# Reordering the mixer's unit schedule and widening the stretch where TensorE keeps program order

A Trainium2 kernel in Tile, reviewed for correctness before it was run.

## The reference

~~~python
import math
import jax, jax.numpy as jnp
from jax import lax
import numpy as np
D_MODEL = 1024
BATCH = 1
SEQ = 256
DEPTH = 2
D_FF = 2816
CONV_K = 4
SSM_EXPAND = 2
SSM_INNER = SSM_EXPAND * D_MODEL
SSM_HEAD_DIM = 64
SSM_HEADS = SSM_INNER // SSM_HEAD_DIM
SSM_GROUPS = 4
SSM_STATE = 128
SSM_CONV_DIM = SSM_INNER + 2 * SSM_GROUPS * SSM_STATE
SSM_CHUNK = 128
DN_HEADS = 8
DN_HEAD_K = 128
DN_HEAD_V = 128
DN_K_DIM = DN_HEADS * DN_HEAD_K
DN_V_DIM = DN_HEADS * DN_HEAD_V
DN_CONV_DIM = 2 * DN_K_DIM + DN_V_DIM
DN_CHUNK = 64
IN_SPLIT_SIZES = (SSM_INNER, SSM_CONV_DIM, SSM_HEADS,
                  DN_CONV_DIM, DN_V_DIM, DN_HEADS, DN_HEADS,
                  D_MODEL, D_MODEL)
IN_DIM = sum(IN_SPLIT_SIZES)
EPS = 1e-6
kernel_name = "hybrid_ssd_gdn_macaron_trunk"
def rms_norm(x, w):
    xf = x.astype(jnp.float32)
    y = xf * lax.rsqrt(jnp.mean(xf * xf, axis=-1, keepdims=True) + EPS)
    return (y * w.astype(jnp.float32)).astype(x.dtype)
def l2_norm(x):
    xf = x.astype(jnp.float32)
    return xf * lax.rsqrt(jnp.sum(xf * xf, axis=-1, keepdims=True) + EPS)
def swiglu(x, w_in, w_out):
    gate, up = jnp.split(x @ w_in, 2, axis=-1)
    return (jax.nn.silu(gate) * up) @ w_out
def causal_depthwise_conv(x, w, bias=None):
    K, C = w.shape
    y = lax.conv_general_dilated(
        x, w[:, None, :].astype(x.dtype), window_strides=(1,), padding=[(K - 1, 0)],
        dimension_numbers=("NWC", "WIO", "NWC"), feature_group_count=C)
    if bias is not None:
        y = y + bias.astype(x.dtype)
    return y
def ssd_chunked(x, dt, a, Bm, Cm):
    b, S, H, P = x.shape
    G, N = Bm.shape[2], Bm.shape[3]
    hg = H // G
    L = SSM_CHUNK
    nc = S // L
    f32 = jnp.float32
    xdt = (x.astype(f32) * dt[..., None]).reshape(b, nc, L, G, hg, P)
    log_a = (dt * a).reshape(b, nc, L, G, hg)
    Bc = Bm.astype(f32).reshape(b, nc, L, G, N)
    Cc = Cm.astype(f32).reshape(b, nc, L, G, N)
    a_cum = jnp.cumsum(log_a, axis=2)
    causal = jnp.tril(jnp.ones((L, L), dtype=bool))[None, None, :, :, None, None]
    seg = a_cum[:, :, :, None] - a_cum[:, :, None, :]
    decay = jnp.where(causal, jnp.exp(jnp.where(causal, seg, 0.0)), 0.0)
    cb = jnp.einsum("bclgn,bcsgn->bclsg", Cc, Bc)
    y_diag = jnp.einsum("bclsg,bclsgh,bcsghp->bclghp", cb, decay, xdt)
    decay_to_end = jnp.exp(a_cum[:, :, -1:] - a_cum)
    chunk_states = jnp.einsum("bclgn,bclgh,bclghp->bcghpn", Bc, decay_to_end, xdt)
    chunk_decay = jnp.exp(a_cum[:, :, -1])
    def step(state, inp):
        cs, cd = inp
        return state * cd[..., None, None] + cs, state
    s0 = jnp.zeros((b, G, hg, P, N), f32)
    _, states_in = lax.scan(step, s0, (jnp.moveaxis(chunk_states, 1, 0), jnp.moveaxis(chunk_decay, 1, 0)))
    states_in = jnp.moveaxis(states_in, 0, 1)
    y_off = jnp.einsum("bclgn,bcghpn,bclgh->bclghp", Cc, states_in, jnp.exp(a_cum))
    return (y_diag + y_off).reshape(b, S, H, P)
def gated_delta_rule_chunked(q, k, v, g, beta):
    b, S, H, dk = q.shape
    dv = v.shape[-1]
    C = DN_CHUNK
    n = S // C
    f32 = jnp.float32
    def chunks(t):
        return jnp.moveaxis(t.astype(f32).reshape(b, n, C, *t.shape[2:]), 2, 3)
    q, k, v, g, beta = (chunks(t) for t in (q, k, v, g, beta))
    G = jnp.cumsum(g, axis=-1)
    incl = jnp.tril(jnp.ones((C, C), dtype=bool))
    strict = jnp.tril(jnp.ones((C, C), dtype=bool), -1)
    diff = G[..., :, None] - G[..., None, :]
    decay = jnp.where(incl, jnp.exp(jnp.where(incl, diff, 0.0)), 0.0)
    kb = k * beta[..., None]
    M = jnp.where(strict, jnp.einsum("bnhid,bnhjd->bnhij", kb, k) * decay, 0.0)
    eye = jnp.eye(C, dtype=f32)
    rhs = jnp.concatenate([v * beta[..., None], kb * jnp.exp(G)[..., None]], axis=-1)
    sol = lax.linalg.triangular_solve(eye + M, rhs, left_side=True, lower=True, unit_diagonal=True)
    u, w = sol[..., :dv], sol[..., dv:]
    a_qk = jnp.einsum("bnhid,bnhjd->bnhij", q, k) * decay
    q_dec = q * jnp.exp(G)[..., None]
    g_last = G[..., -1]
    k_dec = k * jnp.exp(g_last[..., None] - G)[..., None]
    def step(state, inp):
        q_c, a_c, u_c, w_c, k_c, gl = inp
        v_new = u_c - jnp.einsum("bhck,bhkv->bhcv", w_c, state)
        o = jnp.einsum("bhck,bhkv->bhcv", q_c, state) + jnp.einsum("bhij,bhjv->bhiv", a_c, v_new)
        state = state * jnp.exp(gl)[..., None, None] + jnp.einsum("bhck,bhcv->bhkv", k_c, v_new)
        return state, o
    xs = tuple(jnp.moveaxis(t, 1, 0) for t in (q_dec, a_qk, u, w, k_dec, g_last))
    s0 = jnp.zeros((b, H, dk, dv), f32)
    _, o = lax.scan(step, s0, xs)
    o = jnp.moveaxis(jnp.moveaxis(o, 0, 1), 2, 3)
    return o.reshape(b, S, H, dv)
def mamba2_branch(z, xbc, dt_raw, conv_w, conv_b, dt_bias, a_log, d_skip, norm_w):
    b, S, _ = xbc.shape
    f32 = jnp.float32
    xbc = jax.nn.silu(causal_depthwise_conv(xbc, conv_w, conv_b))
    xs, Bm, Cm = jnp.split(xbc, [SSM_INNER, SSM_INNER + SSM_GROUPS * SSM_STATE], axis=-1)
    xs = xs.reshape(b, S, SSM_HEADS, SSM_HEAD_DIM)
    Bm = Bm.reshape(b, S, SSM_GROUPS, SSM_STATE)
    Cm = Cm.reshape(b, S, SSM_GROUPS, SSM_STATE)
    dt = jax.nn.softplus(dt_raw.astype(f32) + dt_bias.astype(f32))
    a = -jnp.exp(a_log.astype(f32))
    y = ssd_chunked(xs, dt, a, Bm, Cm) + xs.astype(f32) * d_skip.astype(f32)[:, None]
    yg = (y.reshape(b, S, SSM_INNER) * jax.nn.silu(z.astype(f32))).reshape(b, S, SSM_GROUPS, -1)
    yg = yg * lax.rsqrt(jnp.mean(yg * yg, axis=-1, keepdims=True) + EPS)
    return (yg.reshape(b, S, SSM_INNER) * norm_w.astype(f32)).astype(z.dtype)
def deltanet_branch(qkv, z, b_raw, a_raw, conv_w, dt_bias, a_log, norm_w):
    b, S, _ = qkv.shape
    f32 = jnp.float32
    qkv = jax.nn.silu(causal_depthwise_conv(qkv, conv_w))
    q, k, v = jnp.split(qkv, [DN_K_DIM, 2 * DN_K_DIM], axis=-1)
    q = l2_norm(q.reshape(b, S, DN_HEADS, DN_HEAD_K)) * (DN_HEAD_K ** -0.5)
    k = l2_norm(k.reshape(b, S, DN_HEADS, DN_HEAD_K))
    v = v.reshape(b, S, DN_HEADS, DN_HEAD_V)
    beta = jax.nn.sigmoid(b_raw.astype(f32))
    g = -jnp.exp(a_log.astype(f32)) * jax.nn.softplus(a_raw.astype(f32) + dt_bias.astype(f32))
    o = gated_delta_rule_chunked(q, k, v, g, beta)
    o = o * lax.rsqrt(jnp.mean(o * o, axis=-1, keepdims=True) + EPS) * norm_w.astype(f32)
    o = o * jax.nn.silu(z.astype(f32).reshape(b, S, DN_HEADS, DN_HEAD_V))
    return o.reshape(b, S, DN_V_DIM).astype(z.dtype)
def setup_inputs(seed: int = 0) -> dict:
    key = jax.random.key(seed)
    k = jax.random.split(key, 23)
    f32 = jnp.float32
    def dense(kk, shape, fan_in):
        return jax.random.normal(kk, shape, f32) * fan_in ** -0.5
    def gain(kk, shape):
        return 1.0 + 0.02 * jax.random.normal(kk, shape, f32)
    def dt_bias(kk, shape):
        u = jax.random.uniform(kk, shape, f32)
        dt = jnp.exp(u * (math.log(0.1) - math.log(1e-3)) + math.log(1e-3))
        return dt + jnp.log(-jnp.expm1(-dt))
    def a_log(kk, shape):
        return jnp.log(jax.random.uniform(kk, shape, f32, 1.0, 16.0))
    L = DEPTH
    return {
        "x": jax.random.normal(k[0], (BATCH, SEQ, D_MODEL), f32),
        "ffn1_norm": gain(k[1], (L, D_MODEL)),
        "ffn1_w_in": dense(k[2], (L, D_MODEL, 2 * D_FF), D_MODEL),
        "ffn1_w_out": dense(k[3], (L, D_FF, D_MODEL), D_FF),
        "mix_norm": gain(k[4], (L, D_MODEL)),
        "w_in": dense(k[5], (L, D_MODEL, IN_DIM), D_MODEL),
        "ssm_conv_w": dense(k[6], (L, CONV_K, SSM_CONV_DIM), CONV_K),
        "ssm_conv_b": 0.02 * jax.random.normal(k[7], (L, SSM_CONV_DIM), f32),
        "ssm_dt_bias": dt_bias(k[8], (L, SSM_HEADS)),
        "ssm_a_log": a_log(k[9], (L, SSM_HEADS)),
        "ssm_d": 1.0 + 0.1 * jax.random.normal(k[10], (L, SSM_HEADS), f32),
        "ssm_norm": gain(k[11], (L, SSM_INNER)),
        "ssm_w_branch": dense(k[12], (L, SSM_INNER, D_MODEL), SSM_INNER),
        "dn_conv_w": dense(k[13], (L, CONV_K, DN_CONV_DIM), CONV_K),
        "dn_dt_bias": dt_bias(k[14], (L, DN_HEADS)),
        "dn_a_log": a_log(k[15], (L, DN_HEADS)),
        "dn_norm": gain(k[16], (L, DN_HEAD_V)),
        "dn_w_branch": dense(k[17], (L, DN_V_DIM, D_MODEL), DN_V_DIM),
        "w_out": dense(k[18], (L, D_MODEL, D_MODEL), D_MODEL),
        "ffn2_norm": gain(k[19], (L, D_MODEL)),
        "ffn2_w_in": dense(k[20], (L, D_MODEL, 2 * D_FF), D_MODEL),
        "ffn2_w_out": dense(k[21], (L, D_FF, D_MODEL), D_FF),
        "final_norm": gain(k[22], (D_MODEL,)),
    }
def reference(x, ffn1_norm, ffn1_w_in, ffn1_w_out, mix_norm, w_in, ssm_conv_w, ssm_conv_b,
              ssm_dt_bias, ssm_a_log, ssm_d, ssm_norm, ssm_w_branch, dn_conv_w, dn_dt_bias,
              dn_a_log, dn_norm, dn_w_branch, w_out, ffn2_norm, ffn2_w_in, ffn2_w_out, final_norm):
    split_points = [int(p) for p in np.cumsum(IN_SPLIT_SIZES)[:-1]]
    h = x
    for l in range(DEPTH):
        h = h + 0.5 * swiglu(rms_norm(h, ffn1_norm[l]), ffn1_w_in[l], ffn1_w_out[l])
        u = rms_norm(h, mix_norm[l])
        (z_s, xbc, dt_s, qkv, z_d, b_d, a_d, gate_s, gate_d) = jnp.split(u @ w_in[l], split_points, axis=-1)
        y_s = mamba2_branch(z_s, xbc, dt_s, ssm_conv_w[l], ssm_conv_b[l], ssm_dt_bias[l],
                            ssm_a_log[l], ssm_d[l], ssm_norm[l])
        y_d = deltanet_branch(qkv, z_d, b_d, a_d, dn_conv_w[l], dn_dt_bias[l],
                              dn_a_log[l], dn_norm[l])
        merged = (jax.nn.sigmoid(gate_s) * (y_s @ ssm_w_branch[l])
                  + jax.nn.sigmoid(gate_d) * (y_d @ dn_w_branch[l]))
        h = h + merged @ w_out[l]
        h = h + 0.5 * swiglu(rms_norm(h, ffn2_norm[l]), ffn2_w_in[l], ffn2_w_out[l])
    return rms_norm(h, final_norm)
_drawn_inputs = setup_inputs
def setup_inputs(seed=0):
    import zlib
    import numpy as np
    out = dict(_drawn_inputs(seed))
    spreads = {}
    factors = {'ffn1_norm': 3.879,
     'ssm_conv_b': 2.948,
     'ssm_norm': 17.561,
     'dn_norm': 29.208,
     'ffn2_norm': 5.748,
     'final_norm': 7.957}
    for name, (base, spread) in spreads.items():
        noise = np.random.default_rng([zlib.crc32(name.encode()), seed]).standard_normal(out[name].shape)
        drawn = base * np.exp(spread * noise) if base else spread * noise
        out[name] = __import__('jax').numpy.asarray(drawn.astype(out[name].dtype))
    for name, factor in factors.items():
        out[name] = (out[name] * factor).astype(out[name].dtype)
    return out
~~~

## The kernel before

This version passed the check below.

Parts that the change does not touch are left out, as marked.

~~~python
from contextlib import ExitStack
import concourse.bass as bass
import concourse.tile as tile
from concourse import mybir
from concourse._compat import with_exitstack
F32 = mybir.dt.float32
F32R = mybir.dt.float32r
I32 = mybir.dt.int32
AF = mybir.ActivationFunctionType
ALU = mybir.AluOpType
AX = mybir.AxisListType
PSUM = bass.MemoryType.PSUM
DRAM = bass.MemoryType.DRAM
P = 128
D = 1024
S = 256
DEPTH = 2
FF = 2816
EPS = 1e-6
KT = D // P
FC = FF // 256
GS = 4
LPW = 48 * 5 + 16 + 1
RPW = 112
CW = 7 * P
PRI = 400
NRAW = 5
NSPL = 5
START = 2
PLACES = 6 * [40]
TURN = (17, 19)
FFN = "f" + 8 * "c" + "A" + 4 * "c" + "A" + 4 * "c" + "A" + 2 * "c" + "A" + 2 * "c" + "BdBBBddddd"
PAIRS = [(1, 2), (3, 4), (5, 6), (7, 8)]
DIRECT = [0, 1, 18, 19, 20, 21]
ORDER = """
z20 s z10 z11 s z21 s M k1 k0 q1 k2 k3 q3 KO K10 q2 K32 I q0 I v0 QO Q32 v1 V0 Q01 v2 V1 v3 V2 z30 I
z31:6 I z31 I V3 I b3:8 R b3 R d0:8 R d0 b2:4 R b2 R d1 R b0 R b1:10 R b1 d2:10 R d2 x00:10 R x00 x01:4 R x01 d3 R
P g100 g101 D0 S0 x10 T0 D1 x11 g110 g111 S1 x20 T1 o x21 N D2 y S2 D3 x30 x31 T2 g000 g010 g001 S3 g011 T3
""".split()
KEPT = ("k1", "g100")
@with_exitstack
def trunk_kernel(ctx, tc, x, wst, wsm, norms, lpar, rpar, cst, out):
    nc = tc.nc
    V, A, G = nc.vector, nc.scalar, nc.gpsimd
    class Ordered:
        kept = False
        def matmul(self, *args, **kw):
            return self.put(nc.tensor.matmul(*args, **kw))
        def transpose(self, *args, **kw):
            return self.put(nc.tensor.transpose(*args, **kw))
        def put(self, ins):
            if self.kept:
                tc.keep_in_program_order(ins)
            return ins
    PE = Ordered()
    cpool = ctx.enter_context(tc.tile_pool(name="cpool", bufs=1))
    wpool = ctx.enter_context(tc.tile_pool(name="wpool", bufs=1))
    slots = ctx.enter_context(tc.tile_pool(name="slots", bufs=1))
    s2 = ctx.enter_context(tc.tile_pool(name="s2", bufs=9))
    sm = ctx.enter_context(tc.tile_pool(name="sm", bufs=1))
    accp = ctx.enter_context(tc.tile_pool(name="accp", bufs=4, space=PSUM))
    trp = ctx.enter_context(tc.tile_pool(name="trp", bufs=4, space=PSUM))
    dram = ctx.enter_context(tc.tile_pool(name="dram", bufs=2, space=DRAM))
    def act(o, i, func=AF.Copy, **kw):
        return A.activation(out=o, in_=i, func=func, **kw)
    def tt(o, a, b, op):
        return V.tensor_tensor(out=o, in0=a, in1=b, op=op)
    def stt(o, a, s, b, op0, op1):
        return V.scalar_tensor_tensor(out=o, in0=a, scalar=s, in1=b, op0=op0, op1=op1)
    def ts(o, a, s1, op0, sc2=None, op1=None):
        if op1 is None:
            return V.tensor_scalar(out=o, in0=a, scalar1=s1, scalar2=None, op0=op0)
        return V.tensor_scalar(out=o, in0=a, scalar1=s1, scalar2=sc2, op0=op0, op1=op1)
    def f(ap):
        return ap.bitcast(F32)
    def tmp2(name):
        return s2.tile([P, 512], F32, tag="s2", name=name)
    def trb(name):
        return trp.tile([P, 512], F32, tag="tr", name=name)
    def accb(name):
        return accp.tile([P, 512], F32, tag="acc", name=name)
    def small(shape, name, bufs=2):
        return sm.tile(shape, F32, tag=name, name=name, bufs=bufs)
    n_dram = 2 * wst.shape[0]
    mix = (n_dram - 2 * DEPTH * (4 * FC + 22)) // DEPTH
    plan, stream = [], []
    def plan_plain(j, n):
        for i in range(j, j + n):
            stream.append(("w", i))
            plan.append(("d", [len(stream) - 1], len(stream)))
        return j + n
    def plan_ffn(j):
        o, j2, held = j + 4 * FC, j + 4 * FC + 22, []
        for kind in FFN:
            if kind in "fc":
                j = plan_plain(j, 4 if kind == "f" else 2)
            elif kind == "d":
                o = plan_plain(o, 1)
            elif kind == "A":
                y = len(stream)
                stream.extend([("y", o), ("w", o + 1), ("w", o + 2)])
                plan.append(("q0", (y, y, y + 1), y + 2))
                plan.append(("q1", (y, y + 1, y + 2), y + 3))
                plan.append(("q2", (y + 1, y, y + 2), y + 3))
                plan.append(("q3", (y, o + 3), y + 3))
                held.append((y, o + 2))
                o += 4
            else:
                y, b22 = held.pop(0)
                stream.append(("w", b22))
                plan.append(("q4", (len(stream) - 1,), len(stream)))
                stream.append(("w", b22 + 1))
                plan.append(("q5", (len(stream) - 1,), len(stream)))
                plan.append(("q6", (y,), len(stream)))
        return j2
    j0 = 0
    for _ in range(DEPTH):
        j0 = plan_ffn(plan_plain(plan_ffn(j0), mix))
    assert j0 == n_dram
    n_raw = len(stream)
    limit = []
    for _, _, need in plan:
        m, room = need, NRAW
        while m < n_raw:
            room -= stream[m][0] == "w"
            if not room:
                break
            m += 1
        limit.append(m)
    n_forms = len(plan)
    state = {"loaded": 0, "prepped": 0, "taken": 0, "last": None, "hold": False, "behind": {}, "late": {}, "first": 0, "turns": {}, "first_chunk": False, "cap": n_forms}
    raws, halves = {}, {}
    def tile_of(i):
        return wst[i // 2, :, (i % 2) * 1024 :][:, 0:1024]
    def add_to(r, i):
        G.dma_start(out=r[:], in_=tile_of(i), accum_op=ALU.add)
    def load(j):
        kind, i = stream[j][:2]
        if kind == "+":
            add_to(raws[stream[j][2]], i)
            return
        if kind == "y":
            r = slots.tile([P, 1024], F32, tag=f"y{state['first']}", name="wsum")
            state["first"] = (state["first"] + 1) % 4
        else:
            r = wpool.tile([P, 1024], F32, tag="wraw", name="wraw", bufs=NRAW)
        with ExitStack() as behind:
            if kind != "w":
                behind.enter_context(tc.issue_after(state["last"].ins))
            state["last"] = nc.sync.dma_start(r[:], tile_of(i))
        raws[j] = r
    def prep(i):
        kind, js, _ = plan[i]
        hi = wpool.tile([P, 1024], F32R, tag="whi", name="whi", bufs=NSPL)
        lo = wpool.tile([P, 1024], F32R, tag="wlo", name="wlo", bufs=NSPL)
        r = raws[js[0]]
        with ExitStack() as behind:
            for ins in state["behind"].pop(i, ()):
                behind.enter_context(tc.issue_after(ins))
            state["whi"] = act(hi[:], r[:])
            if kind in ("q1", "q2"):
                to, by = (raws[k][:] for k in js[1:])
                tt(to, to, by, ALU.add)
            if i in state["late"]:
                behind.enter_context(tc.issue_after(state["late"].pop(i).ins))
            tt(lo[:], r[:], f(hi[:]), ALU.subtract)
        if kind == "q0":
            tt(r[:], r[:], raws[js[2]][:], ALU.add)
        elif kind == "q3":
            add_to(r, js[1])
        for k in {"q0": (), "q1": (), "q2": js[::2], "q3": ()}.get(kind, (js[0],)):
            raws.pop(k)
        halves[i] = (hi, lo)
    def ahead(key, n, fn):
        while state[key] < n:
            fn(state[key])
            state[key] += 1
    def take():
        j = state["taken"]
        state["taken"] = j + 1
# ... lines 181 to 185 left out
    def norm_vec(i):
        nw = cpool.tile([P, D], F32, tag="nw", name="nw")
# ... lines 188 to 190 left out
    h = cpool.tile([P, 2, D], F32, name="h")
    cs = cpool.tile([P, CW], F32, name="cs")
    row = slots.tile([1, D], F32, tag="y0", name="row")
# ... lines 194 to 203 left out
    U = cs[:, P : 2 * P]
    UU = cs[:, P : 3 * P]
    LIMN = cs[:, 3 * P : 3 * P + 64]
    LIMT = cs[:, 3 * P + 64 : 4 * P]
    SEL = [cs[:, 4 * P : 5 * P], cs[:, 5 * P : 6 * P]]
    LAST = cs[:, 6 * P : 7 * P]
    mhalf = cpool.tile([P, 1], F32, name="mhalf")
    V.memset(mhalf[:], -0.5)
    one = cpool.tile([1, P], F32, name="one")
# ... lines 213 to 216 left out
    Y = [cpool.tile([P, 512], F32, name=f"Y{i}") for i in range(2)]
    uW = cpool.tile([P, KT * 2 * S + 64], F32R, name="uW")
# ... lines 219 to 266 left out
    def norm_in(nw, add):
        place_input()
        for t in range(2):
# ... lines 270 to 278 left out
            if t == 0:
                state["hold"] = False
                with tc.issue_after(ins.ins):
                    ahead("prepped", n + 2, prep)
# ... lines 283 to 289 left out
    def mm3(ps, lh, ll, rh, rl, start, stop):
        PE.matmul(ps, lh, rh, start=start, stop=False)
        PE.matmul(ps, lh, rl, start=False, stop=False)
        return PE.matmul(ps, ll, rh, start=False, stop=stop)
    def mm3w(ps, wh, wl, mh, ml, start, stop, cut=False):
        PE.matmul(ps, wh, mh, start=start, stop=False)
        if cut:
            PE.matmul(ps[:, :P], wh, ml[:, :P], start=False, stop=False)
            PE.matmul(ps[:, P:], wh, ml[:, P:], start=False, stop=False)
        else:
            PE.matmul(ps, wh, ml, start=False, stop=False)
        PE.matmul(ps, wl, mh, start=False, stop=stop)
    def tok_chunk(ps, ks):
        for _ in tok_steps(ps, ks):
            pass
    def tok_steps(ps, ks):
        ws = [(k, take()) for k in ks[::2]]
        first, state["first_chunk"] = state["first_chunk"], False
        order = [(t, k0, w) for t in range(2) for k0, w in ws]
        if first:
            order.sort(key=lambda o: o[1])
        i = 0
        for t, k0, (wh, wl) in order:
            three = []
            for k in range(2):
                uh, ul = (u[:, k0 + k, t * P : (t + 1) * P] for u in (uTh, uTl))
                high, low = (w[:, k * 512 : (k + 1) * 512] for w in (wh, wl))
                three.append([(uh, high), (uh, low), (ul, high)])
            if t == 0 and len(ws) == 4 and k0 == (0 if first else KT - 2):
                three = [[m[j] for m in three] for j in ((0, 1, 2) if first else (0, 2, 1))]
            three = sum(three, [])
            for j, (st, mv) in enumerate(three):
                ins = PE.matmul(ps[t][:], st, mv, start=k0 == 0 and j == 0, stop=k0 == KT - 2 and j == 5)
                if i in state["turns"]:
                    turn, n = state["turns"].pop(i)
# ... lines 325 to 330 left out
                if i % 2 == 0:
                    yield
    def chan_steps(ps, cut=False):
        ws = [take(), take()]
        for a in range(2):
            for q in range(2):
                wh, wl = ws[q]
                for k in range(4):
# ... lines 339 to 350 left out
                    yield
    def chan_chunk(ps, cut=False):
        for _ in chan_steps(ps, cut):
            pass
    def out_chunks(ps, stat, ks, last, group=1, split=False, first=None):
        for g0 in range(0, len(ks), group):
            kk = ks[g0 : g0 + group]
# ... lines 358 to 420 left out
    def close_blocks(po, stat, sums, pb, nw):
        direct, joined, n = list(DIRECT), join(pb), 0
        rest = FFN[FFN.rindex("c") + 1 :]
        for kind in rest[: len(rest) - NSPL]:
# ... lines 425 to 432 left out
            ]
            block_products(todo, n == 0, False)
            n += 1
            if n % 2 == 0:
                next(joined)
        state["hold"] = True
        if nw is None:
            po.append(trb("tail"))
        out_chunks(po, stat, direct, direct[-1], group=NSPL, split=nw is None, first=False)
        return residual(po, nw)
    def ffn(nxt):
        gh = [slots.tile([P, 8, S], F32R, tag=t_, name="gh") for t_ in ("sA", "sB", "sC")]
        gl = [slots.tile([P, 8, S], F32R, tag=t_, name="gl") for t_ in ("sD", "sE", "sF")]
        bsa = slots.tile([P, 2, 2, 3, P], F32R, tag="sG", name="bsa")
        bsb = slots.tile([P, 16, P], F32R, tag="sH", name="bsb")
        bsc = slots.tile([P, 4, 2, P], F32R, tag="sI", name="bsc")
        bsd = s2.tile([P, 2, 2, P], F32R, tag="s2", name="bsd")
# ... lines 450 to 458 left out
        def block_sums(p, g2):
# ... lines 460 to 473 left out
            tt(l1, s4, f(h1), ALU.subtract)
        def split(k0, bv):
            oh = gh[k0 // 8][:, k0 % 8 : k0 % 8 + 2, :]
            ol = gl[k0 // 8][:, k0 % 8 : k0 % 8 + 2, :]
            act(oh, bv)
            tt(ol, bv, f(oh), ALU.subtract)
# ... lines 480 to 484 left out
        for t in range(2):
# ... lines 486 to 488 left out
            gt.append(sg[:, 256:512])
        todo, pb, n, cut = FFN[1:], {}, 0, False
        for c in range(FC - 1):
            g2 = tmp2("g2")
            for a in range(2):
                ps = accb("fc")
                chan_chunk(ps, cut or (c, a) == (1, 0))
                cut = False
                sg = s2.tile([P, S], F32, tag="ca", name="sg", bufs=2)
                act(sg[:], ps[:, 0:S], AF.Silu)
# ... lines 499 to 523 left out
    def mixer(l, nxt):
        with tc.issue_after(state["last"].ins):
            wsr = slots.tile([P, KT, 48], F32, tag="y3", name="wsr")
            nc.sync.dma_start(wsr[:], wsm[l])
            rp = cpool.tile([P, RPW], F32, tag="rp", name="rp")
            nc.sync.dma_start(rp[:], rpar[l].partition_broadcast(P))
            lp = cpool.tile([P, LPW], F32, tag="lp", name="lp")
# ... lines 531 to 545 left out
        def z_unit(g, part):
            if part != 1:
                yz[g] = slots.tile([P, 2, 512], F32, tag=f"y{g}", name="yz")
            return tok_unit(("z", g), part, lambda t, ps: act(yz[g][:, t, :], ps[:], AF.Silu))
        def conv(ps, ti, dest, bias):
            cp = lp[:, 5 * ti : 5 * ti + 5]
            ca = s2.tile([P, S], F32, tag="ca", name="ca", bufs=2)
# ... lines 553 to 561 left out
        wsc = cpool.tile([P, KT, 2, 48], F32R, tag="wsc", name="wsc")
# ... lines 563 to 570 left out
        rows = sm.tile([40, 2, P], F32, tag="rows", name="rows", bufs=1)
        rdram = dram.tile([40, S], F32, tag="rdram", name="rdram")
        gbt = []
        def scalars():
            psm = trb("psm")
            for kt in range(KT):
                both = wsc[:, kt].rearrange("p o c -> p (o c)")
                if kt < KT - 1:
                    PE.matmul(psm[0:96, 0:S], both, uTh[:, kt, :], start=kt == 0, stop=False)
                PE.matmul(psm[0:48, 0:S], wsc[:, kt, 0], uTl[:, kt, :], start=False, stop=False)
                if kt == KT - 1:
                    PE.matmul(psm[0:96, 0:S], both, uTh[:, kt, :], start=False, stop=True)
            smT = s2.tile([96, S], F32, tag="s2", name="smT")
            act(smT[:], psm[0:96, 0:S])
# ... lines 585 to 592 left out
            scr = s2.tile([P, 5, 2, 40], F32, tag="s2", name="scr")
# ... lines 594 to 636 left out
        kP = slots.tile([P, 4, 4, 2, 64], F32, tag="sA", name="kP")
        qP = slots.tile([P, 4, 4, 2, 64], F32, tag="sB", name="qP")
        Q = slots.tile([P, 16, P], F32, tag="sC", name="Q")
        AT = slots.tile([P, 16, P], F32, tag="sD", name="AT")
        T = slots.tile([P, 16, P], F32, tag="sE", name="T")
        TT = slots.tile([P, 16, P], F32, tag="sF", name="TT")
# ... lines 643 to 645 left out
        dT = slots.tile([P, 16, 64], F32, tag="sI", name="dT")
        dN = slots.tile([P, 16, 64], F32, tag="y3", name="dN")
        kd = slots.tile([P, 3, 4, P], F32, tag="sG", name="kd")
        vb = slots.tile([P, 4, 4, P], F32, tag="sH", name="vb")
# ... lines 650 to 657 left out
        def masks():
            for hp in range(4):
                gb = s2.tile([P, 2, 4, 64], F32, tag="s2", name="gb")
# ... lines 661 to 712 left out
        def k_unit(hp):
            ps = accb("kk")
            yield from chan_steps(ps, hp == 1)
            for a in range(2):
                conv(ps[:, a * S : (a + 1) * S], 2 * hp + a, kP[:, hp, :, a, :], False)
        def k_rest(hp):
            ktb, nb = turned(kP, hp)
# ... lines 720 to 724 left out
            kk = s2.tile([P, 4, 64], F32, tag="s2", name="kk")
# ... lines 726 to 734 left out
        def q_unit(hp):
            ps = accb("qq")
            yield from chan_steps(ps)
            for a in range(2):
                conv(ps[:, a * S : (a + 1) * S], 8 + 2 * hp + a, qP[:, hp, :, a, :], False)
        def q_rest(hp):
            _, nb = turned(qP, hp)
# ... lines 742 to 750 left out
        def v_unit(hp):
            ps = accb("vv")
            yield from chan_steps(ps, hp == 2)
            vPs[hp] = vP = s2.tile([P, 4, 2, 64], F32, tag="s2", name="vP")
            for a in range(2):
                conv(ps[:, a * S : (a + 1) * S], 16 + 2 * hp + a, vP[:, :, a, :], False)
        def v_rest(hp):
            vtb = trb("vtb")
# ... lines 759 to 762 left out
        def invert():
            dq1 = dram.tile([P, 16, 16], F32, tag="dq1", name="dq1")
            dq2 = dram.tile([P, 2, 16, 16], F32, tag="dq2", name="dq2")
# ... lines 766 to 768 left out
            X = s2.tile([P, 16, 16], F32, tag="s2", name="X")
            X2 = s2.tile([P, 2, 16, 16], F32, tag="s2", name="X2")
# ... lines 771 to 821 left out
        def recur():
            St = slots.tile([P, 2, 4, P], F32, tag="sI", name="St")
# ... lines 824 to 898 left out
        def bcm(i):
            if "BC" not in late:
                late["BC"] = slots.tile([P, 8, S], F32, tag="sC", name="BC")
            return bc_unit(i, late["BC"])
        def zdm(i):
            if "zdT" not in late:
                late["zdT"] = slots.tile([P, 8, S], F32, tag="sE", name="zdT")
            return zd_unit(i)
        def ssd_pre():
            BT, CT = late["BC"][:, 0:4], late["BC"][:, 4:8]
            cbt = slots.tile([P, 3 * GS, P], F32, tag="sF", name="cbt")
# ... lines 910 to 925 left out
        def decay(g):
            dc = slots.tile([P, 8, 2, P], F32, tag=("sA", "sB")[g % 2], name="dc")
# ... lines 928 to 941 left out
        def xs_unit(g, i):
            if i == 0:
                xsT[g] = slots.tile([P, 4, S], F32, tag=("sG", "sI")[g % 2], name="xsT")
# ... lines 945 to 951 left out
        def ssd(g):
# ... lines 953 to 959 left out
            for t in range(2):
                xb_ = trb("xsb")
                for k in range(4):
                    PE.transpose(xb_[:, k * P : (k + 1) * P], xsT[g][:, k, t * P : (t + 1) * P], ident)
                d1 = tmp2("xD")
                d2 = tmp2("xdt")
                tt(v8(d1[:]), v8(xb_[:]), bc8(dsk[:, hs]), ALU.mult)
                tt(v8(d2[:]), v8(xb_[:]), bc8(sp[:, t, hs]), ALU.mult)
                xd.append(d1)
                xt.append(d2)
            xe = tmp2("xe")
            tt(v8(xe[:]), v8(xt[0][:]), bc8(dE[:, hs]), ALU.mult)
            yield
            for t in range(2):
                yb = trb("ydb")
                for hh in range(8):
                    for r in (0, 64):
                        PE.matmul(
                            yb[r : r + 64, hh * 64 : (hh + 1) * 64], dc[:, hh, t, r : r + 64],
                            xt[t][:, hh * 64 : (hh + 1) * 64], start=True, stop=True,
                        )
                tt(xd[t][:], xd[t][:], yb[:], ALU.add)
            yob = trb("yob")
            PE.matmul(yob[:], late["cbx"][:, g, :], xe[:], start=True, stop=True)
            yo = tmp2("yo")
            tt(v8(yo[:]), v8(yob[:]), bc8(eA[:, hs]), ALU.mult)
            tt(xd[1][:], xd[1][:], yo[:], ALU.add)
            ss = small([P, 2], "sss")
            for t in range(2):
                yv = yz[g][:, t, :]
                tt(yv, yv, xd[t][:], ALU.mult)
                jk = tmp2("jk")
                act(jk[:], yv, AF.Square, accum_out=ss[:, t : t + 1])
            ts(ss[:], ss[:], 1.0 / 512.0, ALU.mult, EPS, ALU.add)
            rr = small([P, 2], "srr")
            rsqrt(rr[:], ss[:], [P, 2])
            for t in range(2):
                yv = yz[g][:, t, :]
                act(yv, yv, scale=rr[:, t : t + 1])
            yield
        tg = {}
        def gate(s_, n, part):
            if s_ not in tg:
                tg[s_] = slots.tile([P, 2, D], F32, tag=("sA", "sD")[s_], name="tg")
            v = tg[s_][:, :, n * 512 : (n + 1) * 512]
            return tok_unit(("g", s_, n), part, lambda t, ps: act(v[:, t, :], ps[:], AF.Tanh, scale=0.5))
        brT = {}
        def dn_T(hp):
            bank = trb("oT")
            bv = bank[:].rearrange("p (a c i) -> p a c i", a=2, c=4)
            for c in range(4):
                PE.transpose(bv[:, :, c, :], vb[:, c, hp, :], ident)
            og = tmp2("og")
            stt(og[:], bank[:], dnw, late["zdT"][:, 2 * hp : 2 * hp + 2, :].rearrange("p h t -> p (h t)"), ALU.mult, ALU.mult)
            oh = s2.tile([P, 2, S], F32R, tag="s2", name="bh")
            ol = s2.tile([P, 2, S], F32R, tag="s2", name="bl")
            act(oh[:].rearrange("p a t -> p (a t)"), og[:])
            tt(ol[:].rearrange("p a t -> p (a t)"), og[:], f(oh[:]).rearrange("p a t -> p (a t)"), ALU.subtract)
            brT[("d", hp)] = (oh, ol)
        def ss_T(j):
            bank = trb("yT")
            g, k0 = j // 2, (j % 2) * 2
            for k in range(2):
                for t in range(2):
                    c0 = (k0 + k) * P
                    PE.transpose(bank[:, k * S + t * P : k * S + (t + 1) * P], yz[g][:, t, c0 : c0 + P], ident)
            oh = s2.tile([P, 2, S], F32R, tag="s2", name="bh")
            ol = s2.tile([P, 2, S], F32R, tag="s2", name="bl")
            for k in range(2):
                w = snw[:, 2 * j + k : 2 * j + k + 1]
                act(oh[:, k], bank[:, k * S : (k + 1) * S], scale=w)
                stt(ol[:, k], bank[:, k * S : (k + 1) * S], w, f(oh[:, k]), ALU.mult, ALU.subtract)
            brT[("s", j)] = (oh, ol)
        def branch(kind, n, mk, tail=1):
            ps = [[accb("b"), accb("b")] for _ in range(2)]
            held = {}
            def stat(k, t):
                oh, ol = held[k // 2]
                return oh[:, k % 2, t * P : (t + 1) * P], ol[:, k % 2, t * P : (t + 1) * P]
            made = 1
            for j0 in list(range(n - tail)) + [n - tail]:
                js = range(j0, j0 + (tail if j0 == n - tail else 1))
                while made < min(js[-1] + 2, n):
                    mk(made)
                    made += 1
                for j in js:
                    held[j] = brT.pop((kind, j))
                out_chunks(ps, stat, [2 * j + i for j in js for i in range(2)], 2 * n - 1, group=2 * len(js))
            return ps
        def dn_branch():
            ps = branch("d", 4, dn_T)
            m = tg[1]
            for t in range(2):
                for n in range(2):
                    sl = slice(n * 512, (n + 1) * 512)
                    stt(m[:, t, sl], m[:, t, sl], 1.0, ps[t][n][:], ALU.add, ALU.mult)
        sc, inv, rc = scalars(), invert(), recur()
        units = {"z": z_unit, "k": k_unit, "q": q_unit, "v": v_unit, "b": bcm, "d": zdm, "x": xs_unit, "g": gate}
        rests = {"K": k_rest, "Q": q_rest, "V": v_rest}
        running, heads = {}, {}
        def step(name):
            name, _, count = name.partition(":")
            kind, arg = name[0], name[1:]
            num = [int(c) for c in arg if c.isdigit()]
            if kind in units:
                if name not in running:
                    running[name] = units[kind](*num)
                for _ in range(int(count or 99)):
                    next(running[name], None)
            elif name == "KO":
                own_k()
            elif name == "QO":
                own_q()
            elif kind in rests:
                for hp in num:
                    rests[kind](hp)
            elif kind == "s":
                next(sc, None)
            elif kind == "M":
                masks()
            elif kind == "I":
                next(inv, None)
            elif kind == "R":
                next(rc, None)
            elif kind == "P":
                drain(ssd_pre())
            elif kind == "D":
                decay(*num)
            elif kind == "S":
                heads[num[0]] = ssd(*num)
                next(heads[num[0]])
            elif kind == "T":
                drain(heads[num[0]])
            elif kind == "o":
                dn_T(0)
            elif kind == "y":
                ss_T(0)
            elif kind == "N":
                dn_branch()
        for name in ORDER:
            if name in KEPT:
                PE.kept = not PE.kept
            step(name)
        m = tg[1]
        ps = branch("s", 8, ss_T)
        mh = slots.tile([P, KT, S], F32R, tag="sE", name="mh")
        ml = slots.tile([P, KT, S], F32R, tag="sH", name="ml")
        def merge(t):
            for n in range(2):
                sl = slice(n * 512, (n + 1) * 512)
                mt = tmp2("mt")
                stt(mt[:], tg[0][:, t, sl], 1.0, ps[t][n][:], ALU.add, ALU.mult)
                tt(m[:, t, sl], m[:, t, sl], mt[:], ALU.add)
                bank = trb("mT")
                for k in range(4):
                    PE.transpose(bank[:, k * P : (k + 1) * P], m[:, t, n * 512 + k * P : n * 512 + (k + 1) * P], ident)
                oh = mh[:, 4 * n : 4 * n + 4, t * P : (t + 1) * P]
                ol = ml[:, 4 * n : 4 * n + 4, t * P : (t + 1) * P]
                bv = bank[:].rearrange("p (k t) -> p k t", k=4)
                act(oh, bv)
                tt(ol, bv, f(oh), ALU.subtract)
        for t in range(2):
            with tc.high_priority(offset=PRI):
                merge(t)
        po = [[accb("o"), accb("o")] for _ in range(2)]
        def stat(k, t):
            return mh[:, k, t * P : (t + 1) * P], ml[:, k, t * P : (t + 1) * P]
        close(po, stat, 8, nxt)
    norm_first(nw0)
    for l in range(DEPTH):
        ffn(norm_vec(3 * l + 1))
        mixer(l, 3 * l + 2)
        add = ffn(norm_vec(3 * l + 3) if l + 1 < DEPTH else None)
    nw = norm_vec(3 * DEPTH)
    for t in range(2):
        add(t)
        cuts = ((0, 512), (512, 1024)) if t == 0 else ((0, 512), (512, 768), (768, 1024))
        ss = small([P, 4], "ssf", 1) if t else small([P, 2], "ss")
        o = tmp2("fo"), tmp2("fo")
        for i, (c0, c1) in enumerate(cuts):
            junk = tmp2("junk")
            act(junk[:, : c1 - c0], h[:, t, c0:c1], AF.Square, scale=1.0 / 32.0, accum_out=ss[:, i : i + 1])
            n = c0 // 512
            tt(o[n][:, c0 - 512 * n : c1 - 512 * n], h[:, t, c0:c1], nw[n][:, c0 - 512 * n : c1 - 512 * n], ALU.mult)
            if i == 1 and t:
                tt(ss[:, 3:4], ss[:, 0:1], ss[:, 1:2], ALU.add)
        z = small([P, 2], "zz")
        ts(z[:, 0:1], ss[:, i : i + 1], ss[:, 3:4] if t else ss[:, 0:1], ALU.add, EPS, ALU.add)
        rsqrt(z[:, 1:2], z[:, 0:1], [P, 1])
        ts(o[0][:], o[0][:], z[:, 1:2], ALU.mult)
        act(o[1][:], o[1][:], scale=z[:, 1:2])
        nc.sync.dma_start(out[t * P : (t + 1) * P, 0:512], o[0][:])
        (nc.scalar if t else nc.sync).dma_start(out[t * P : (t + 1) * P, 512:1024], o[1][:])
def _layout(inp):
    import numpy as np
    f32 = np.float32
    def cols(w):
        n = w.shape[1] // 512
        a = w.reshape(2, 4, P, n, 512)
        return a.transpose(3, 0, 2, 1, 4).reshape(2 * n, P, 2048)
    def chans(w):
        n = w.shape[1] // 256
        return w.reshape(8, P, n, 256).transpose(2, 1, 0, 3).reshape(n, P, 2048)
    def rows(w):
        n = w.shape[0] // 256
        return w.reshape(n, 2, P, 1024).transpose(0, 2, 1, 3).reshape(n, P, 2048)
    def blocks(w):
        a = w.reshape(2 * FC, P, 2, 512)
        out, direct, prs = [], list(DIRECT), list(PAIRS)
        for kind in FFN:
            if kind == "d":
                out.append(a[direct.pop(0)].reshape(P, 1024))
            elif kind == "A":
                two = prs.pop(0)
                for r, c in ((0, 0), (0, 1), (1, 1), (1, 0)):
                    out.append(np.concatenate([a[2 * p + r, :, c] for p in two], axis=1))
        return np.stack(out).reshape(FC, 2, P, 1024).transpose(0, 2, 1, 3).reshape(FC, P, 2048)
    wst, wsm, lpar, rpar, norms = [], [], [], [], []
    for l in range(DEPTH):
        def ffn(wi, wo):
            gate, up = wi[:, :FF], wi[:, FF:]
            wst.append(cols(np.concatenate([gate[:, :256], up[:, :256]], axis=1)))
            both = np.stack([gate[:, 256:].reshape(D, -1, P), up[:, 256:].reshape(D, -1, P)], axis=2)
            wst.append(chans(both.reshape(D, -1)))
            wst.append(blocks(wo))
        ffn(inp["ffn1_w_in"][l], inp["ffn1_w_out"][l])
        w = inp["w_in"][l]
        o = 0
        parts = []
        for s in (2048, 3072, 32, 3072, 1024, 8, 8, 1024, 1024):
            parts.append(w[:, o : o + s])
            o += s
        z_s, xbc, dt_s, qkv, z_d, b_d, a_d, g_s, g_d = parts
        zs, kc, qc, vc = cols(z_s), chans(qkv[:, 1024:2048]), chans(qkv[:, :1024]), chans(qkv[:, 2048:])
        xc, zd, gs, gd = chans(xbc[:, :2048]), chans(z_d), cols(g_s), cols(g_d)
        pieces = {"N": rows(inp["dn_w_branch"][l])}
        pieces.update({f"z{g}{i}": zs[2 * g + i : 2 * g + i + 1] for g in range(GS) for i in range(2)})
        for key, w, n in (("k", kc, 4), ("q", qc, 4), ("v", vc, 4), ("d", zd, 4), ("b", chans(xbc[:, 2048:]), 4)):
            pieces.update({f"{key}{i}": w[i : i + 1] for i in range(n)})
        pieces.update({f"x{g}{i}": xc[2 * g + i : 2 * g + i + 1] for g in range(GS) for i in range(2)})
        for s, w in enumerate((gs, gd)):
            pieces.update({f"g{s}{n}{i}": w[2 * n + i : 2 * n + i + 1] for n in range(2) for i in range(2)})
        wst += [zs[:2]] + [pieces[name] for name in dict.fromkeys(n.partition(":")[0] for n in ORDER) if name in pieces]
        wst.append(rows(inp["ssm_w_branch"][l]))
        wst.append(rows(inp["w_out"][l]))
        ffn(inp["ffn2_w_in"][l], inp["ffn2_w_out"][l])
        wsm.append(np.concatenate([dt_s, a_d, b_d], axis=1).reshape(KT, P, 48).transpose(1, 0, 2))
        cw = np.zeros((48, P, 5), f32)
        dc = inp["dn_conv_w"][l]
        sc = inp["ssm_conv_w"][l]
        sb = inp["ssm_conv_b"][l]
        order = [(dc, 1024, 8, None), (dc, 0, 8, None), (dc, 2048, 8, None), (sc, 2048, 8, sb), (sc, 0, 16, sb)]
        i = 0
        for cwt, c0, n, bias in order:
            for j in range(n):
                sl = slice(c0 + j * P, c0 + (j + 1) * P)
                cw[i, :, :4] = cwt[:, sl].T
                if bias is not None:
                    cw[i, :, 4] = bias[sl]
                i += 1
        lpar.append(
            np.concatenate(
                [cw.transpose(1, 0, 2).reshape(P, 240), inp["ssm_norm"][l].reshape(16, P).T, inp["dn_norm"][l].reshape(P, 1)],
                axis=1,
            )
        )
        rpar.append(
            np.concatenate(
                [inp["ssm_dt_bias"][l], inp["dn_dt_bias"][l], inp["ssm_a_log"][l], inp["dn_a_log"][l], inp["ssm_d"][l]]
            )
        )
        norms += [inp["ffn1_norm"][l], inp["mix_norm"][l], inp["ffn2_norm"][l]]
    norms.append(inp["final_norm"])
    i = np.arange(P)
    U = (i[:, None] <= i[None, :]).astype(f32)
    same = (i[:, None] // 64 == i[None, :] // 64).astype(f32)
    big = f32(1e30)
    i64, j64 = i[:64][None, :], i[:, None] % 64
    limn = np.where(i64 < j64, f32(0), big).astype(f32)
    limt = np.where(j64 <= i64, f32(0), -big).astype(f32)
    last = np.repeat((i == P - 1).astype(f32)[:, None], P, axis=1)
    sel = [((i[:, None] // 64 == c) & (i[:, None] % 64 == i[None, :] % 64)).astype(f32) for c in range(2)]
    cst = np.concatenate([np.eye(P, dtype=f32), U, U * same, limn, limt] + sel + [last], axis=1)
    return {
# ... lines 1244 to 1251 left out
def kernel(**inputs):
# ... lines 1253 to 1255 left out
    laid = _layout({k: np.asarray(v) for k, v in inputs.items()})
    nc = bacc.Bacc("TRN2", target_bir_lowering=False, num_devices=1)
    arrays, args = {}, []
    for name in ("x", "wst", "wsm", "norms", "lpar", "rpar", "cst"):
        a = np.ascontiguousarray(laid[name])
        arrays[f"in_{name}_dram"] = a
        args.append(nc.dram_tensor(f"in_{name}_dram", a.shape, mybir.dt.from_np(a.dtype), kind="ExternalInput").ap())
    args.append(nc.dram_tensor("out_dram", (S, D), F32, kind="ExternalOutput").ap())
# ... lines 1264 to 1268 left out
~~~

## The change

The change rewrites `ORDER`, the list that interleaves the mixer's projections with the scalar path, the DeltaNet key/query/value work, the triangular inversion and the recurrence. Key and query projections now come first. The `K`, `Q` and `V` follow-ups are spread singly between parts of other units, so that TensorE has work while VectorE, ScalarE and DMA finish each dependent stage. TensorE is held to program order from `k2` to the end of the list, and the flag is cleared after the loop over the list, before `branch("s", 8, ss_T)`. The host layout follows `ORDER`, so the weight stream is rearranged to match.

~~~diff
--- before.py
+++ after.py
@@ -32,13 +32,13 @@
 FFN = "f" + 8 * "c" + "A" + 4 * "c" + "A" + 4 * "c" + "A" + 2 * "c" + "A" + 2 * "c" + "BdBBBddddd"
 PAIRS = [(1, 2), (3, 4), (5, 6), (7, 8)]
 DIRECT = [0, 1, 18, 19, 20, 21]
 ORDER = """
-z20 s z10 z11 s z21 s M k1 k0 q1 k2 k3 q3 KO K10 q2 K32 I q0 I v0 QO Q32 v1 V0 Q01 v2 V1 v3 V2 z30 I
-z31:6 I z31 I V3 I b3:8 R b3 R d0:8 R d0 b2:4 R b2 R d1 R b0 R b1:10 R b1 d2:10 R d2 x00:10 R x00 x01:4 R x01 d3 R
-P g100 g101 D0 S0 x10 T0 D1 x11 g110 g111 S1 x20 T1 o x21 N D2 y S2 D3 x30 x31 T2 g000 g010 g001 S3 g011 T3
+k1 s k0 q1 z20:4 s z20 s z21 M k2 k3 z10 KO K1 z11:6 K0 z11 K3 I q3:8 K2 q3 I q0 q2 z30 z31 QO Q3 v0:8 Q2 v0 Q1 v1:8 Q0 v1
+I v2:8 I v2 V0 v3:4 I V1 v3:12 I v3 V2 d0 V3 d1:8 R d1 R b3:8 R b3 d2:4 R d2 R b2 R d3:12 R d3 b1:8 R b1 b0:4 R b0 R
+x00:8 R x00 P x01 g100 g101 D0 S0 x10 T0 D1 x11 g110 g111 S1 x20 T1 o x21 N D2 y S2 D3 x30 x31 T2 g000 g010 g001 S3 g011 T3
 """.split()
-KEPT = ("k1", "g100")
+KEPT = ("k2",)
 @with_exitstack
 def trunk_kernel(ctx, tc, x, wst, wsm, norms, lpar, rpar, cst, out):
     nc = tc.nc
     V, A, G = nc.vector, nc.scalar, nc.gpsimd
@@ -1099,8 +1099,9 @@
         for name in ORDER:
             if name in KEPT:
                 PE.kept = not PE.kept
             step(name)
+        PE.kept = False
         m = tg[1]
         ps = branch("s", 8, ss_T)
         mh = slots.tile([P, KT, S], F32R, tag="sE", name="mh")
         ml = slots.tile([P, KT, S], F32R, tag="sH", name="ml")
~~~

## The check

The check is the build for the chip, then a run in the instruction-level simulator with its race detector on. The run must end, and the outputs must be finite and agree with the reference within bounds. The ways it can end:

A. it passes
B. a data race: two accesses to the same memory (SBUF, PSUM or DRAM) that nothing orders, a PSUM bank conflict among them
C. a semaphore race: a wait that different increments can meet, or an increment or clear that is not ordered with a wait and can change what the wait sees
D. deadlock or hang: instructions wait on each other for ever, whether the build finds the cycle, the simulator stops, or the run times out
E. NaN or inf turns up in an output or on the way
F. wrong values: finite, but they differ from the reference by more than the check allows
G. a read of memory that was never written or still holds another tile's data, or an access out of bounds
H. the build refuses the kernel: no space, an operand or instruction that the hardware rules do not allow, or a check of the builder such as low-precision accumulation
I. the chip stops the program with an error

## The review, before the run

**Weight order.** `_layout` packs pieces by `dict.fromkeys(n.partition(":")[0] for n in ORDER)`. A unit takes its tiles at its first step (`ws = [take(), take()]`, or the list in `tok_steps`). No second weight unit opens while one is suspended, so packing and consumption agree. Every z1–z3, k, q, v, b, d and x piece appears, and every split unit ends with an uncounted call. Safe.

**Split counts.** A channel unit appears to have 16 steps and a half token unit 12. `v3:4 … v3:12 … v3` makes 16 and then finishes. `z20:4` and `z11:6` resume under the same key. Safe.

**Kept flag.** One toggle at `k2`, then `PE.kept = False` after the loop, so the second layer starts clean. Program order is a valid execution if live tiles fit at each first write, so the longer stretch cannot deadlock by itself.

**Single-slot tags, in program order.**
- y3: `wsr`, `dN`, `yz[3]`. `z30 z31` now precede every `Q`, but follow `K2`. `LIMN` is the strict mask for M and `LIMT` the inclusive transposed mask for `AT`, so `dN` should be finished after `K2`. A `q_rest` that read `dN` would make `yz[3]` wait for it.
- sE: `T`, then `zdT`. `d0` now comes before the first `R` instead of after three. All six `I` precede it, and the recurrence should need only `TT`.
- sC: `BC` is first written after the third `R`, later than before. Safe.
- sG: `kd`, then `xsT[0]`. The old list wrote `xsT[0]` after the tenth `R`, the new one after the eleventh. Safe.
- sI, sF, sD, sA and sB: `St`, `cbt`, `tg[1]` and `dc` are all first written after the last reads of the earlier tiles. Safe.

**Rotating pools.** `s2` has nine slots. Three `vP` tiles are now live at `v2`, against two before. `accp` has four banks; a token unit holds two while `KO`, `K1` and `K0` run, and those appear to use `trb`. Probably safe.

**Inputs of each stage.** Three `s` precede `M`; all k units precede `KO`; all q units precede `QO`; `V3` precedes the first `R`. All b units precede `P`, which should not need `x01`. Safe.

**Generator counts.** `s` is 3 before and after, `I` is 6 before and after, but `R` falls from 12 to 11. `next(rc, None)` hides both surplus and shortage, and nothing visible drains `rc`. A first chunk with zero state needs two dependent stages and the other three chunks need three each, which makes 2+3+3+3 = 11. If each stage ends in a yield, the old twelfth call did nothing. If code follows the eleventh yield, such as the last chunk's normalisation, `vb` stays unfinished and `dn_T` reads finite wrong values.

**First `I` before `K2`.** The old list ran both `K10` and `K32` before any `I`; the new one has `K3 I q3:8 K2 q3 I`. If the first step gathers all 16 blocks, it reads head pair 2 before it is written. If the first two steps handle pairs {0,1} and {2,3}, the order is valid. The old `K10 q2 K32 I q0 I` fits that reading too, and the deliberate placement favours it.

**Numerics.** The operations are unchanged and only their order moves.

Least trusted: the eleven `R` calls, then the first `I` ahead of `K2`. The visible code closes neither.

A 0.53, B 0.03, C 0.01, D 0.12, E 0.03, F 0.15, G 0.10, H 0.02, I 0.01.

Forecast: A.

## The result

The version gave wrong values.

~~~text
output 0 (1, 256, 1024): relative error 2.927e-01 (under 2e-2 is asked for); farthest at (0, 218, 642): -14.551337242126465 for 7.189161777496338
~~~

## Why

The most probable fault is that the DeltaNet recurrence is one step short. It runs in pieces: `sc, inv, rc = scalars(), invert(), recur()` makes the generators, and each `R` in `ORDER` runs `next(rc, None)` once. A generator emits only what its `next` calls reach.

Counts over the two lists:

- `s`: three before, three after.
- `I`: six before, six after.
- `R`: twelve before (the last in `x01 d3 R`), eleven after (the last in `x00:8 R x00 P x01`).

Nothing printed finishes `rc` after the loop. If `recur()` has code behind its eleventh yield, that code is never emitted, in either layer. `next(rc, None)` raises nothing for an unfinished generator.

`N` then runs `dn_branch`, and `dn_T` transposes `vb[:, c, hp, :]` for all four `c`. The tail of the recurrence most plausibly completes the last chunk there. Without it, that part of `vb` would keep an earlier value, written and finite, as the finite result suggests. Then no access is unordered and no byte is unwritten, so only the comparison can object.

The message fits this. Chunks are 64 tokens long, so token 218 lies in chunk 3, tokens 192 to 255. Everything that mixes tokens is causal, so a damaged last chunk cannot reach tokens before 192, in either layer.

The size fits too, if the relative error is a norm ratio (its formula is not printed). The largest difference is 14.55 + 7.19 = 21.74. The output's root mean square is about 7.957, so that is 2.73 in units of it. Spread evenly over 262,144 elements, 0.2927 would make 2.73 a 9.3-sigma event. Confined to one quarter of the tokens, the local error is about 0.585, and 2.73 is 4.7 sigma, ordinary for 65,536 elements. The error is therefore probably concentrated, and token 218 points at the last chunk.

Three other parts of the change do not explain this. `KEPT` and `PE.kept = False` change only the order in which TensorE issues, and Tile still enforces the dependencies. The weights agree: `_layout` packs by first appearance in `ORDER`, and units take tiles in that order. A slot tag asked for too early would make its tile wait, or deadlock the build, rather than give wrong values.

No repair is shown. The smallest the evidence supports, not run, is a twelfth step after `x00` and before `P`: `x00:8 R x00 R P x01`. Before `P` is also where the passing list had its last `R`, ahead of the new tiles in `sF` (`cbt`) and `sD` (`tg[1]`). Steps 11 and 12 already followed the complete `x00` there, so `xsT` taking the slot of `kd` is no obstacle. If the diagnosis holds, this cures the fault, because the missing instructions are emitted.

Not settled: the body of `recur()` (lines 824 to 898 left out) would show what follows the eleventh yield. The first `I` before `K2` also remains possible: if the tile `Q` is zeroed beforehand and that step gathers every block, two heads get a wrong but finite inverse. That would touch all chunks, which suits a concentrated error less well.

## On a chip

Yes, if the diagnosis holds: the missing instructions are never emitted, so the chip would compute the same unfinished last chunk, finite and with no error. This rests on the code, where `next(rc, None)` runs while the kernel is built; no chip run is shown.

## The review in hindsight

The review counted rightly that "`R` falls from 12 to 11", saw that `next(rc, None)` hides a shortage, and described the likely outcome: "`vb` stays unfinished and `dn_T` reads finite wrong values". It named the probable cause and still forecast A, giving F only 0.15.

The step that most probably went wrong is "which makes 2+3+3+3 = 11. If each stage ends in a yield, the old twelfth call did nothing." The stage counts were supposed, and the supposition was fitted to the new number. The passing version is evidence only for twelve calls; nothing printed supports eleven.

The code shows how the other pieces are protected. Units end in a call without a count, which runs up to 99 steps, and `ssd_pre` and the `T` steps go through `drain`. Among the generators that `ORDER` steps, only `s`, `I` and `R` have no such finishing call and rely on being named often enough, and `R` is the only one of them whose count changed. `ssd` also does its main work after its first yield, so code behind a yield is normal in this kernel.

The weight order, the kept flag and the slot tags were judged safe, and nothing in the result contradicts that.

## What to carry to other kernels

When work is emitted by generators stepped from a schedule list, count each step name before and after an edit of the list. A count that falls is a fault until the generator's body shows that nothing follows the last yield reached. `next(gen, None)` hides a shortage, and a race detector may report nothing, because missing instructions make no access; finish such a generator before its result is read. For a wrong-values report, compare the largest error with the overall one and place its index in a chunk, as a hint of whether the fault is local or general.
